# Reordering TensorE work in the chunked RWKV-7 recurrence and the start of the layer-0 output projection

A Trainium2 kernel in raw Bass, reviewed for correctness before it was run.

## The reference

~~~python
import jax, jax.numpy as jnp
from jax import lax
import numpy as np
D_MODEL = 1024
BATCH = 1
SEQ = 256
DEPTH = 2
LRU_WIDTH = 512
LRU_BLOCKS = 8
LRU_BLOCK = LRU_WIDTH // LRU_BLOCKS
LRU_C = 8.0
CONV_WIDTH = 4
RWKV_HEADS = 8
RWKV_HEAD = 64
RWKV_WIDTH = RWKV_HEADS * RWKV_HEAD
W_LORA = 64
A_LORA = 64
G_LORA = 128
LN_X_EPS = 1e-5 * RWKV_HEAD
MLSTM_HEADS = 8
MLSTM_HEAD = 128
MLSTM_WIDTH = MLSTM_HEADS * MLSTM_HEAD
MLSTM_CHUNK = 128
D_FF = 2816
N_EXPERTS = 8
TOP_K = 2
EXPERT_BLOCK = 256
RMS_EPS = 1e-6
EVEN_IN = 2 * LRU_WIDTH + 3 * RWKV_WIDTH + W_LORA + A_LORA + G_LORA
ODD_IN = 2 * MLSTM_WIDTH + 2 * MLSTM_HEADS
kernel_name = 'hybrid_rglru_rwkv7_mlstm_moe'
def rms_norm(x, w):
    x32 = x.astype(jnp.float32)
    y = x32 * lax.rsqrt(jnp.mean(x32 * x32, axis=-1, keepdims=True) + RMS_EPS)
    return y.astype(x.dtype) * w
def causal_dwconv(x, w, b):
    y = lax.conv_general_dilated(
        x, w[:, None, :].astype(x.dtype), window_strides=(1,),
        padding=[(w.shape[0] - 1, 0)],
        dimension_numbers=('NWC', 'WIO', 'NWC'),
        feature_group_count=x.shape[-1])
    return y + b
def token_shift(x):
    return jnp.pad(x, ((0, 0), (1, 0), (0, 0)))[:, :-1]
def swiglu(x, w1, w3, w2):
    return (jax.nn.silu(x @ w1) * (x @ w3)) @ w2
def linear_recurrence(a, b):
    def combine(l, r):
        return l[0] * r[0], r[0] * l[1] + r[1]
    return lax.associative_scan(combine, (a, b), axis=1)[1]
def rg_lru(xc, gate_a_w, gate_a_b, gate_x_w, gate_x_b, lam):
    B, S, _ = xc.shape
    xb = xc.reshape(B, S, LRU_BLOCKS, LRU_BLOCK)
    r = jax.nn.sigmoid(jnp.einsum('bsgi,gij->bsgj', xb, gate_a_w).reshape(B, S, LRU_WIDTH) + gate_a_b)
    i = jax.nn.sigmoid(jnp.einsum('bsgi,gij->bsgj', xb, gate_x_w).reshape(B, S, LRU_WIDTH) + gate_x_b)
    log_a = -LRU_C * r * jax.nn.softplus(-lam)
    is_first = (jnp.arange(S) == 0)[None, :, None]
    mult = jnp.where(is_first, 1.0, jnp.sqrt(-jnp.expm1(2.0 * log_a)))
    return linear_recurrence(jnp.exp(log_a), mult * i * xc)
def rwkv7_scan(r, w, k, v, kk, a):
    B, S, H, N = r.shape
    def step(state, inp):
        r_t, w_t, k_t, v_t, kk_t, a_t = inp
        sa = jnp.einsum('bhvk,bhk->bhv', state, -kk_t)
        state = (state * w_t[:, :, None, :]
                 + sa[..., None] * (kk_t * a_t)[:, :, None, :]
                 + v_t[..., None] * k_t[:, :, None, :])
        return state, jnp.einsum('bhvk,bhk->bhv', state, r_t)
    xs = tuple(jnp.moveaxis(t, 1, 0) for t in (r, w, k, v, kk, a))
    _, y = lax.scan(step, jnp.zeros((B, H, N, N), jnp.float32), xs)
    return jnp.moveaxis(y, 0, 1)
def rwkv7_mix(p_rw, shift_mu, w0, w_up, a0, a_up, g_up, k_k, k_a, r_k, ln_x_w, ln_x_b):
    B, S, _ = p_rw.shape
    p = p_rw.astype(jnp.float32)
    p = p + shift_mu * (token_shift(p) - p)
    cuts = [RWKV_WIDTH, 2 * RWKV_WIDTH, 3 * RWKV_WIDTH, 3 * RWKV_WIDTH + W_LORA,
            3 * RWKV_WIDTH + W_LORA + A_LORA]
    r, k, v, xw, xa, xg = jnp.split(p, cuts, axis=-1)
    w_log = -jax.nn.softplus(-(w0 + jnp.tanh(xw) @ w_up)) - 0.5
    decay = jnp.exp(-jnp.exp(w_log))
    a = jax.nn.sigmoid(a0 + xa @ a_up)
    g = jax.nn.sigmoid(xg) @ g_up
    def heads(t):
        return t.reshape(B, S, RWKV_HEADS, RWKV_HEAD)
    kk = heads(k * k_k)
    kk = kk / jnp.maximum(jnp.sqrt(jnp.sum(kk * kk, axis=-1, keepdims=True)), 1e-12)
    r, k, v, decay, a = heads(r), heads(k), heads(v), heads(decay), heads(a)
    k = k * (1.0 + (a - 1.0) * k_a.reshape(RWKV_HEADS, RWKV_HEAD))
    y = rwkv7_scan(r, decay, k, v, kk, a)
    mu = jnp.mean(y, axis=-1, keepdims=True)
    var = jnp.mean(jnp.square(y - mu), axis=-1, keepdims=True)
    y = ((y - mu) * lax.rsqrt(var + LN_X_EPS)).reshape(B, S, RWKV_WIDTH) * ln_x_w + ln_x_b
    bonus = jnp.sum(r * k * r_k, axis=-1, keepdims=True) * v
    y = y + bonus.reshape(B, S, RWKV_WIDTH)
    return y * g
def mlstm_chunkwise(q, k, v, ig, logf):
    B, H, S, dk = q.shape
    dv = v.shape[-1]
    L = MLSTM_CHUNK
    nc = S // L
    q = q * (dk ** -0.5)
    def chunks(t):
        return jnp.moveaxis(t.reshape(t.shape[:2] + (nc, L) + t.shape[3:]), 2, 0)
    causal = jnp.tril(jnp.ones((L, L), dtype=bool))
    def step(carry, inp):
        C, n, m = carry
        qc, kc, vc, igc, lfc = inp
        b = jnp.cumsum(lfc, axis=-1)
        dlog = jnp.where(causal, b[..., :, None] - b[..., None, :] + igc[..., None, :], -jnp.inf)
        inter = b + m[..., None]
        m_t = jnp.maximum(inter, jnp.max(dlog, axis=-1))
        dmat = jnp.exp(dlog - m_t[..., None])
        s = jnp.einsum('bhtd,bhsd->bhts', qc, kc) * dmat
        sc = jnp.exp(inter - m_t)
        num = sc[..., None] * jnp.einsum('bhtd,bhde->bhte', qc, C) + jnp.einsum('bhts,bhse->bhte', s, vc)
        den = sc * jnp.einsum('bhtd,bhd->bht', qc, n) + jnp.sum(s, axis=-1)
        h = num / jnp.maximum(jnp.abs(den), jnp.exp(-m_t))[..., None]
        b_last = b[..., -1]
        wlog = b_last[..., None] - b + igc
        m_new = jnp.maximum(b_last + m, jnp.max(wlog, axis=-1))
        wts = jnp.exp(wlog - m_new[..., None])
        dec = jnp.exp(b_last + m - m_new)
        C = dec[..., None, None] * C + jnp.einsum('bhs,bhsd,bhse->bhde', wts, kc, vc)
        n = dec[..., None] * n + jnp.einsum('bhs,bhsd->bhd', wts, kc)
        return (C, n, m_new), h
    init = (jnp.zeros((B, H, dk, dv), jnp.float32), jnp.zeros((B, H, dk), jnp.float32),
            jnp.zeros((B, H), jnp.float32))
    _, h = lax.scan(step, init, (chunks(q), chunks(k), chunks(v), chunks(ig), chunks(logf)))
    return jnp.moveaxis(h, 0, 2).reshape(B, H, S, dv)
def moe_swiglu(xn, w_router, w1, w3, w2):
    B, S, D = xn.shape
    T = B * S
    M = T * TOP_K
    xt = xn.reshape(T, D)
    logits = (xt @ w_router).astype(jnp.float32)
    top_logit, top_idx = lax.top_k(logits, TOP_K)
    gates = jax.nn.softmax(top_logit, axis=-1)
    flat_e = top_idx.reshape(-1)
    flat_tok = jnp.repeat(jnp.arange(T, dtype=jnp.int32), TOP_K)
    order = jnp.argsort(flat_e)
    sorted_e = flat_e[order]
    sorted_tok = flat_tok[order]
    sorted_g = gates.reshape(-1)[order]
    counts = jnp.bincount(flat_e, length=N_EXPERTS)
    padded = ((counts + EXPERT_BLOCK - 1) // EXPERT_BLOCK) * EXPERT_BLOCK
    start = jnp.cumsum(counts) - counts
    pend = jnp.cumsum(padded)
    pstart = pend - padded
    dest = pstart[sorted_e] + (jnp.arange(M) - start[sorted_e])
    P = ((M + EXPERT_BLOCK - 1) // EXPERT_BLOCK + N_EXPERTS) * EXPERT_BLOCK
    nblk = P // EXPERT_BLOCK
    buf = jnp.zeros((P, D), xn.dtype).at[dest].set(xt[sorted_tok])
    blk_e = jnp.clip(jnp.searchsorted(pend, jnp.arange(nblk) * EXPERT_BLOCK, side='right'),
                     0, N_EXPERTS - 1)
    def expert_block(args):
        xb, e = args
        return swiglu(xb, w1[e], w3[e], w2[e])
    yb = lax.map(expert_block, (buf.reshape(nblk, EXPERT_BLOCK, D), blk_e))
    y_slot = yb.reshape(P, D)[dest] * sorted_g[:, None].astype(xn.dtype)
    out = jnp.zeros((T, D), xn.dtype).at[sorted_tok].add(y_slot)
    return out.reshape(B, S, D)
def even_layer(x, norm_mix, w_in, conv_w, conv_b, gate_a_w, gate_a_b, gate_x_w, gate_x_b,
               lam, shift_mu, w0, w_up, a0, a_up, g_up, k_k, k_a, r_k, ln_x_w, ln_x_b,
               w_out, norm_ffn, ffn_w1, ffn_w3, ffn_w2):
    xn = rms_norm(x, norm_mix)
    p = xn @ w_in
    lru_x = p[..., :LRU_WIDTH]
    lru_gate = p[..., LRU_WIDTH:2 * LRU_WIDTH]
    p_rw = p[..., 2 * LRU_WIDTH:]
    xc = causal_dwconv(lru_x, conv_w, conv_b).astype(jnp.float32)
    h = rg_lru(xc, gate_a_w, gate_a_b, gate_x_w, gate_x_b, lam)
    y_lru = h * jax.nn.gelu(lru_gate.astype(jnp.float32), approximate=True)
    y_rw = rwkv7_mix(p_rw, shift_mu, w0, w_up, a0, a_up, g_up, k_k, k_a, r_k, ln_x_w, ln_x_b)
    y = jnp.concatenate([y_lru, y_rw], axis=-1).astype(x.dtype)
    x = x + y @ w_out
    return x + swiglu(rms_norm(x, norm_ffn), ffn_w1, ffn_w3, ffn_w2)
def odd_layer(x, norm_mix, w_in, conv_w, conv_b, wq, wk, wv, ig_b, fg_b, mh_norm_w, w_out,
              norm_ffn, router, moe_w1, moe_w3, moe_w2):
    B, S, _ = x.shape
    xn = rms_norm(x, norm_mix)
    p = xn @ w_in
    x_m = p[..., :MLSTM_WIDTH]
    z = p[..., MLSTM_WIDTH:2 * MLSTM_WIDTH]
    ig_pre = p[..., 2 * MLSTM_WIDTH:2 * MLSTM_WIDTH + MLSTM_HEADS]
    fg_pre = p[..., 2 * MLSTM_WIDTH + MLSTM_HEADS:]
    xc = jax.nn.silu(causal_dwconv(x_m, conv_w, conv_b))
    xch = xc.reshape(B, S, MLSTM_HEADS, MLSTM_HEAD)
    q = jnp.einsum('bshi,hij->bhsj', xch, wq).astype(jnp.float32)
    k = jnp.einsum('bshi,hij->bhsj', xch, wk).astype(jnp.float32)
    v = jnp.einsum('bshi,hij->bhsj', x_m.reshape(B, S, MLSTM_HEADS, MLSTM_HEAD), wv).astype(jnp.float32)
    ig = jnp.moveaxis((ig_pre + ig_b).astype(jnp.float32), 2, 1)
    logf = jnp.moveaxis(jax.nn.log_sigmoid((fg_pre + fg_b).astype(jnp.float32)), 2, 1)
    h = jnp.moveaxis(mlstm_chunkwise(q, k, v, ig, logf), 1, 2)
    h = h * lax.rsqrt(jnp.mean(h * h, axis=-1, keepdims=True) + RMS_EPS)
    h = h.reshape(B, S, MLSTM_WIDTH) * mh_norm_w
    h = jax.nn.sigmoid(z.astype(jnp.float32)) * h
    x = x + h.astype(x.dtype) @ w_out
    return x + moe_swiglu(rms_norm(x, norm_ffn), router, moe_w1, moe_w3, moe_w2)
def setup_inputs(seed: int = 0) -> dict:
    key = jax.random.key(seed)
    ks = iter(jax.random.split(key, 64))
    D = D_MODEL
    def nrm(shape, scale):
        return scale * jax.random.normal(next(ks), shape, jnp.float32)
    def gain(n):
        return 1.0 + nrm((n,), 0.05)
    u = jax.random.uniform(next(ks), (LRU_WIDTH,), jnp.float32, 0.9, 0.999)
    base = u ** (1.0 / LRU_C)
    lam = jnp.log(base) - jnp.log1p(-base)
    return {
        'x': nrm((BATCH, SEQ, D), 1.0),
        'l0_norm_mix': gain(D),
        'l0_w_in': nrm((D, EVEN_IN), D ** -0.5),
        'l0_conv_w': nrm((CONV_WIDTH, LRU_WIDTH), CONV_WIDTH ** -0.5),
        'l0_conv_b': nrm((LRU_WIDTH,), 0.02),
        'l0_gate_a_w': nrm((LRU_BLOCKS, LRU_BLOCK, LRU_BLOCK), LRU_BLOCK ** -0.5),
        'l0_gate_a_b': nrm((LRU_WIDTH,), 0.1),
        'l0_gate_x_w': nrm((LRU_BLOCKS, LRU_BLOCK, LRU_BLOCK), LRU_BLOCK ** -0.5),
        'l0_gate_x_b': nrm((LRU_WIDTH,), 0.1),
        'l0_lru_lambda': lam,
        'l0_shift_mu': jax.random.uniform(next(ks), (EVEN_IN - 2 * LRU_WIDTH,), jnp.float32),
        'l0_w0': jnp.linspace(-6.0, 1.0, RWKV_WIDTH, dtype=jnp.float32) + nrm((RWKV_WIDTH,), 0.1),
        'l0_w_up': nrm((W_LORA, RWKV_WIDTH), 0.1),
        'l0_a0': nrm((RWKV_WIDTH,), 0.1),
        'l0_a_up': nrm((A_LORA, RWKV_WIDTH), 0.1),
        'l0_g_up': nrm((G_LORA, RWKV_WIDTH), G_LORA ** -0.5),
        'l0_k_k': 0.85 + nrm((RWKV_WIDTH,), 0.05),
        'l0_k_a': gain(RWKV_WIDTH),
        'l0_r_k': nrm((RWKV_HEADS, RWKV_HEAD), 0.1),
        'l0_ln_x_w': gain(RWKV_WIDTH),
        'l0_ln_x_b': nrm((RWKV_WIDTH,), 0.02),
        'l0_w_out': nrm((LRU_WIDTH + RWKV_WIDTH, D), (LRU_WIDTH + RWKV_WIDTH) ** -0.5),
        'l0_norm_ffn': gain(D),
        'l0_ffn_w1': nrm((D, D_FF), D ** -0.5),
        'l0_ffn_w3': nrm((D, D_FF), D ** -0.5),
        'l0_ffn_w2': nrm((D_FF, D), D_FF ** -0.5),
        'l1_norm_mix': gain(D),
        'l1_w_in': nrm((D, ODD_IN), D ** -0.5),
        'l1_conv_w': nrm((CONV_WIDTH, MLSTM_WIDTH), CONV_WIDTH ** -0.5),
        'l1_conv_b': nrm((MLSTM_WIDTH,), 0.02),
        'l1_wq': nrm((MLSTM_HEADS, MLSTM_HEAD, MLSTM_HEAD), MLSTM_HEAD ** -0.5),
        'l1_wk': nrm((MLSTM_HEADS, MLSTM_HEAD, MLSTM_HEAD), MLSTM_HEAD ** -0.5),
        'l1_wv': nrm((MLSTM_HEADS, MLSTM_HEAD, MLSTM_HEAD), MLSTM_HEAD ** -0.5),
        'l1_ig_b': nrm((MLSTM_HEADS,), 0.1),
        'l1_fg_b': jnp.linspace(3.0, 6.0, MLSTM_HEADS, dtype=jnp.float32) + nrm((MLSTM_HEADS,), 0.1),
        'l1_mh_norm_w': gain(MLSTM_WIDTH),
        'l1_w_out': nrm((MLSTM_WIDTH, D), MLSTM_WIDTH ** -0.5),
        'l1_norm_ffn': gain(D),
        'l1_router': nrm((D, N_EXPERTS), D ** -0.5),
        'l1_moe_w1': nrm((N_EXPERTS, D, D_FF), D ** -0.5),
        'l1_moe_w3': nrm((N_EXPERTS, D, D_FF), D ** -0.5),
        'l1_moe_w2': nrm((N_EXPERTS, D_FF, D), D_FF ** -0.5),
        'final_norm': gain(D),
    }
def reference(x, l0_norm_mix, l0_w_in, l0_conv_w, l0_conv_b, l0_gate_a_w, l0_gate_a_b,
              l0_gate_x_w, l0_gate_x_b, l0_lru_lambda, l0_shift_mu, l0_w0, l0_w_up, l0_a0,
              l0_a_up, l0_g_up, l0_k_k, l0_k_a, l0_r_k, l0_ln_x_w, l0_ln_x_b, l0_w_out,
              l0_norm_ffn, l0_ffn_w1, l0_ffn_w3, l0_ffn_w2,
              l1_norm_mix, l1_w_in, l1_conv_w, l1_conv_b, l1_wq, l1_wk, l1_wv, l1_ig_b,
              l1_fg_b, l1_mh_norm_w, l1_w_out, l1_norm_ffn, l1_router, l1_moe_w1,
              l1_moe_w3, l1_moe_w2, final_norm):
    layer_params = [
        (l0_norm_mix, l0_w_in, l0_conv_w, l0_conv_b, l0_gate_a_w, l0_gate_a_b, l0_gate_x_w,
         l0_gate_x_b, l0_lru_lambda, l0_shift_mu, l0_w0, l0_w_up, l0_a0, l0_a_up, l0_g_up,
         l0_k_k, l0_k_a, l0_r_k, l0_ln_x_w, l0_ln_x_b, l0_w_out, l0_norm_ffn, l0_ffn_w1,
         l0_ffn_w3, l0_ffn_w2),
        (l1_norm_mix, l1_w_in, l1_conv_w, l1_conv_b, l1_wq, l1_wk, l1_wv, l1_ig_b, l1_fg_b,
         l1_mh_norm_w, l1_w_out, l1_norm_ffn, l1_router, l1_moe_w1, l1_moe_w3, l1_moe_w2),
    ]
    for layer in range(DEPTH):
        if layer % 2 == 0:
            x = even_layer(x, *layer_params[layer])
        else:
            x = odd_layer(x, *layer_params[layer])
    return rms_norm(x, final_norm)
_drawn_inputs = setup_inputs
def setup_inputs(seed=0):
    import zlib
    import numpy as np
    out = dict(_drawn_inputs(seed))
    spreads = {}
    factors = {'l1_conv_b': 3.163, 'l1_ig_b': 64.0}
    for name, (base, spread) in spreads.items():
        noise = np.random.default_rng([zlib.crc32(name.encode()), seed]).standard_normal(out[name].shape)
        drawn = base * np.exp(spread * noise) if base else spread * noise
        out[name] = __import__('jax').numpy.asarray(drawn.astype(out[name].dtype))
    for name, factor in factors.items():
        out[name] = (out[name] * factor).astype(out[name].dtype)
    return out
~~~

## The kernel before

This version passed the check below.

Parts that the change does not touch are left out, as marked.

~~~python
from contextlib import ExitStack
import numpy as np
import concourse.bass as bass
from concourse import mybir
ALU = mybir.AluOpType
ACT = mybir.ActivationFunctionType
AX = mybir.AxisListType
F32 = mybir.dt.float32
I32 = mybir.dt.int32
U32 = mybir.dt.uint32
U8 = mybir.dt.uint8
P = 128
T = 256
D = 1024
KD = D // P
CH = T // P
F = 2816
NF = F // P
RS = NF // 2
GROUPS = [(0, 4), (4, 8), (8, 11)]
E = 8
HD = 64
L = 64
NC = T // L
LV = 6
DECAY = float(np.exp(-0.5))
SLOTS = 96
PASSES = -(-T // SLOTS)
HALF = F // 2
QN = HALF // 4
NB = QN // 32
STAGES = 2 * E
UNITS = STAGES * KD
PAIRED = E * NB
USLOTS = 10
OVER_SLOTS = 6
DSLOTS = 6
GATHERS = ((0, 1), (1, 4), (4, 8))
SMALL = (1, 7)
SMALL_CAP = 64
ORDER = [7] + [SMALL.index(p) if p in SMALL else len(SMALL) + [q for q in range(1, E) if q not in SMALL].index(p) for p in range(1, E)]
VECS = {}
NV = 0
# ... lines 44 to 50 left out
EPS, MEAN_D, ONES, BLK, IDENT, BLKM, SU, FLOOR, IOTA, ROWS = [2 * (i > 0) + P * (i - (i > 0)) for i in range(10)]
MASKS, LOW, EYE = ROWS + P, ROWS + 2 * P, ROWS + 2 * P + (LV - 1) * L
MEANS, PICK = EYE + L, EYE + L + 32
TOK, QUARTER, SIDE, EVEN, ODD, SPARE6, SPARE7 = [PICK + 32 + i for i in (0, 2, 3, 4, 5, 6, 7)]
RANKS, FIRST_KEY, SHORT, CAPS = [PICK + 40 + E * i for i in range(4)]
ROWS_LAST = PICK + 40 + 4 * E
NCONST = ROWS_LAST + P
YROWS = 2 * T + 1 + P // 4 + P // 2
# ... lines 59 to 96 left out
def hybrid_rglru_rwkv7_mlstm_moe(nc, A, out):
    ctx = ExitStack()
    with ctx:
        def sb(name, shape, dt=F32):
            return ctx.enter_context(nc.sbuf_tensor(name, shape, dt))
        def sem(name):
            return ctx.enter_context(nc.semaphore(name))
        REG = RS * D
        W = sb("W", [P, 3 * REG + D])
        RA, RB, RC = 0, REG, 2 * REG
        x = sb("x", [P, KD, T])
        xn = sb("xn", [P, KD, T])
        SN = 12900
        SLOT9, PAIR4, PAIR5 = 12384, 8288, 10336
        S = sb("S", [P, SLOT9 + 8 * QN])
# ... lines 112 to 116 left out
        ps = ctx.enter_context(nc.psum_tensor("ps", [P, 8, 512], F32))
# ... lines 118 to 126 left out
        WIN_BLOCKS = [(20, 2), (12, 2), (14, 2), (8, 4), (0, 4), (16, 4), (4, 4)]
        win = []
        at = RA
        for j0, n in WIN_BLOCKS:
            win.append(view(W, at, "p (k n) -> p k n", k=KD, n=n * P))
            at += KD * n * P
        wo0 = view(W, RC, "p (k n) -> p k n", k=KD, n=D)
        small0 = W[:, RC + KD * D:RC + KD * D + 2048]
        gate_a = view(small0, 0, "p (j n) -> p j n", j=4, n=P)
# ... lines 136 to 147 left out
        AR = view(S, take(2048), "p (j c a t) -> p j c a t", j=4, c=NC, a=2, t=L)
# ... lines 149 to 158 left out
        sg = view(S, at0, "p (j t) -> p j t", j=4, t=T)
        at0 = take(4 * NC * (L + 1))
        Gp = view(S, at0, "p (j c t) -> p j c t", j=4, c=NC, t=L + 1)
        lr = view(S, at0, "p (j t) -> p j t", j=4, t=T)
        KB = RA + 2048
        Em = view(W, KB, "p (j c t) -> p j c t", j=4, c=NC, t=L)
        a_ = view(W, KB + 1024, "p (j t) -> p j t", j=4, t=T)
        kk = view(W, KB + 2048, "p (j t) -> p j t", j=4, t=T)
        tmp = view(W, KB + 3072, "p (j t) -> p j t", j=4, t=T)
        Ep = view(W, KB + 4096, "p (j c t) -> p j c t", j=4, c=NC, t=L + 1)
        XX = view(W, RA, "p (q x j t) -> p q x j t", q=4, x=2, j=4, t=L)
        NR = view(W, KB, "p (q j a t) -> p q j a t", q=4, j=4, a=2, t=L)
        RBt = view(W, KB + 2048, "p (q j t) -> p q j t", q=4, j=4, t=L)
        M = view(W, KB + 3072, "p (q j t) -> p q j t", q=4, j=4, t=L)
        Z = view(W, KB + 4096, "p (q j t) -> p q j t", q=4, j=4, t=L)
        ML = view(W, KB + 5120, "p (l q j t) -> p l q j t", l=LV - 1, q=4, j=4, t=L)
        RHS = view(W, KB + 5120, "p (c u j v) -> p c u j v", c=CH, u=2, j=4, v=HD)
# ... lines 176 to 178 left out
        ST = view(W, KB + 11264, "p (c j v) -> p c j v", c=NC - 1, j=4, v=HD)
        XB = KB + 12288
        Vt = view(W, XB, "p (c j v) -> p c j v", c=CH, j=4, v=P)
        Bt = view(W, XB + 1024, "p (c j v) -> p c j v", c=CH, j=4, v=P)
        Ktk = view(W, XB + 2048, "p (c j v) -> p c j v", c=CH, j=4, v=P)
        U = view(W, XB + 6144, "p (c u j v) -> p c u j v", c=CH, u=2, j=4, v=HD)
# ... lines 185 to 187 left out
        OMM = misc[:, 48:62]
        OKA = misc[:, 62:66]
        DSC = misc[:, 66:82].rearrange("p (j c) -> p j c", j=4)
# ... lines 191 to 232 left out
        SG = view(S, take(E * T), "p (e t) -> p e t", e=E, t=T)
        OH = view(S, take(CH * E * SLOTS), "p (c e s) -> p c e s", c=CH, e=E, s=SLOTS)
        xtok = xn[:, :, :].rearrange("p (c k) t -> p c (k t)", c=CH)
        xsc = x[:, :, :].rearrange("p (c k) t -> p c (k t)", c=CH)
        rowsel = S[:, at - CH * E * SLOTS:at - CH * E * SLOTS + E * SLOTS].rearrange("p (b s) -> p b s", s=32)
        xmv = SG[:, :, :].rearrange("p (c e) t -> p c (e t)", c=CH)
        landed, turned = SG[:, 0:3, :].rearrange("p e t -> p (e t)"), SG[:, 3:6, :].rearrange("p e t -> p (e t)")
        UN = 2 * 4 * QN
# ... lines 241 to 252 left out
        LAST = UNITS - KD
# ... lines 254 to 272 left out
        y_rows = nc.dram_tensor("y_rows", (YROWS, D), F32, kind="Internal").ap()
        m_rows = nc.dram_tensor("m_rows", (8, T), F32, kind="Internal").ap()
        x_rows = nc.dram_tensor("x_rows", (T + 1, D), F32, kind="Internal").ap()
        in_x, in_con, in_late = sem("in_x"), sem("in_con"), sem("in_late")
        in_d = [sem(f"in_d{i}") for i in range(7)]
        in_win = in_d[0:7]
        in_wo0 = sem("in_wo0")
        in_u = [sem(f"in_u{i}") for i in range(9)] + [in_late]
        in_w1, in_w3, in_w2 = in_u[0:3], in_u[3:6], in_u[6:9]
        U_BASE, D_BASE = [2] * 9 + [3], 1
# ... lines 283 to 294 left out
        lam_exp, sp4_done, lgelu = sem("lam_exp"), sem("sp4_done"), sem("lgelu")
        conv0, lgate, lgate_out, lth, lroot, y_lru = [sem(n) for n in
            ("conv0", "lgate", "lgate_out", "lth", "lroot", "y_lru")]
        ops_done, tr_done, tr_out, pair_done, pair_out, xt_init, m_raw, low_done, scaled = [sem(n) for n in
            ("ops_done", "tr_done", "tr_out", "pair_done", "pair_out", "xt_init", "m_raw", "low_done", "scaled")]
# ... lines 300 to 303 left out
        ln_mm, ln_c, ln_sq, ln_root, bonus_mm, y_rw = [sem(n) for n in
            ("ln_mm", "ln_c", "ln_sq", "ln_root", "bonus_mm", "y_rw")]
        wo_done, res_done = sem("wo_done"), sem("res_done")
        wo1_part, WP0 = kk_sq, 1
        xt_out, XT0 = kk_ready, 1
# ... lines 309 to 329 left out
        y_half, YH0 = xt_init, 1
        in_wf, WF0 = in_wo0, 16
        rr_done, RR0 = z_done, 1
        ix_done, IX0 = sp4_done, 1
        xg_done, XG0 = omm_done, 3
        ADDS = 4
# ... lines 336 to 349 left out
        def tiles(n, g):
            return (0, 2) if n == 0 and g // 2 in SMALL else (0, 1, 2)
        def hids(n, g):
            return sum(len(tiles(m, i)) for m in range(n) for i in range(STAGES)) + sum(len(tiles(n, i)) for i in range(g))
# ... lines 354 to 359 left out
        SQ = {"mix0": 0, "ffn0": 1, "mix1": 2, "ffn1": 3, "final": 4}
# ... lines 361 to 372 left out
        TURNS = [("project", i) for i in range(10)] + [("gate", i) for i in range(4)] + [("project", 10)]
        PAIRS = []
# ... lines 375 to 377 left out
        SHIFTED = (0, 1, 2, 3, 4, 7, 8)
        MIXAT = {8 + i: i for i in range(4)} | {12 + i: 4 + i for i in range(4)} | {16 + i: 8 + i for i in range(4)} | {20: 12, 21: 13}
        def half(i):
            return slice(HD * i, HD * i + HD)
        @block.sync
        def _(sp):
# ... lines 384 to 388 left out
            for b, (j0, n) in enumerate(WIN_BLOCKS):
                if b:
                    sp.dma_start(win[b], w[:, :, j0 * P:(j0 + n) * P]).then_inc(in_win[b], 16)
                if b == 1:
                    sp.dma_start(cf[:, ONES:], A["cf"][:, ONES:]).then_inc(in_late, 16)
                    sp.dma_start(small0, A["small0"]).then_inc(in_small0, 16)
            sp.dma_start(wo0, A["l0_w_out"].rearrange("(k p) n -> p k n", p=P)).then_inc(in_wo0, 16)
            def ring(w1, w3, w2, h, wait13, wait2):
                for g, (s0, s1) in enumerate(GROUPS):
# ... lines 398 to 405 left out
            f2 = A["l0_ffn_w2"].rearrange("(s p) n -> p s n", p=P)
            sp.wait_ge(y_lru, 1)
            sp.wait_ge(y_done, 4)
            for g, (s0, s1) in enumerate(GROUPS):
                sp.dma_start(w1r[:, :, s0 * P:s1 * P], f1[:, :, s0 * P:s1 * P]).then_inc(in_w1[g], 16)
                sp.dma_start(w3r[:, :, s0 * P:s1 * P], f3[:, :, s0 * P:s1 * P]).then_inc(in_w3[g], 16)
            sp.wait_ge(wo_done, 4)
            for g, (s0, s1) in enumerate(GROUPS):
                sp.dma_start(w2r[:, s0:s1, :], f2[:, s0:s1, :]).then_inc(in_w2[g], 16)
# ... lines 415 to 437 left out
            def chosen_rows(src, p, i, n):
                at = sp.snap(expert[p] * n + i, min_val=n, max_val=E * n - 1)
                return src[bass.ds(at, 1)].rearrange("u p n -> (u p) n")
            def load_u(n, u):
                p, i = divmod(u, 2 * KD)
                src = chosen_rows(u13, p, i, 2 * KD) if p else u13[u]
                sp.dma_start(w13[unit_slot(n, u)], src.rearrange("p (w q n) -> p w q n", w=2, q=4)).then_inc(in_u[unit_slot(n, u)], 16)
            def load_d(n, v):
                p, i = divmod(v, NB)
                src = chosen_rows(u2, p, i, NB) if p else u2[v]
                sp.dma_start(w2t[(PAIRED * n + v) % DSLOTS], src).then_inc(in_d[(PAIRED * n + v) % DSLOTS], 16)
# ... lines 449 to 497 left out
            load_d(0, 4)
            sp.wait_ge(wo_done, 8)
            load_d(0, 1)
            load_d(0, 2)
# ... lines 502 to 523 left out
        def _(pool):
# ... lines 525 to 536 left out
            for src, dst in ((Bm, Bs), (Kt, Ks)):
                nc.gpsimd.tensor_tensor(dst.rearrange("p j (c t) -> p (j c) t", c=NC), src[:, :, :].rearrange("p j (c t) -> p (j c) t", c=NC),
                                        DSC.rearrange("p j c -> p (j c)").unsqueeze(2).broadcast_to([P, 4 * NC, L]), ALU.mult).then_inc(scaled, 1)
            pool.wait_ge(m_raw, 2)
            for lv in range(2, LV):
# ... lines 542 to 580 left out
        def _(pe):
# ... lines 582 to 595 left out
            def project(turn):
# ... lines 597 to 602 left out
                for u in range(2):
                    for k in range(KD):
                        if i == 2 and u == 0:
                            pe.wait_ge(xn_done, k + 1)
                        ins = mm(ps[:, turn % 4, u * T:(u + 1) * T], win[b][:, k, c0 + u * P:c0 + (u + 1) * P],
                                 xn[:, k, :], k == 0, k == KD - 1)
                ins.then_inc(proj, 1)
            def lru_gate(turn):
# ... lines 611 to 616 left out
            def pair(i):
                c2, kind = divmod(i, 3)
                b0 = 4 + 2 * (i % 2)
                if i >= 2:
# ... lines 621 to 623 left out
                for j in range(4):
                    for u in range(2):
                        for par in range(2):
                            h, c = half(par), 2 * c2 + u
                            t = slice(c * L, (c + 1) * L)
                            if kind < 2:
                                ins = mm(ps[half(u), b0 + par, j * P:(j + 1) * P], (Kt, Bm)[kind][h, j, t],
                                         AR[h, j, c, :, :].rearrange("p a t -> p (a t)"), True, True)
                            else:
                                ins = mm(ps[half(u), b0 + par, j * L:(j + 1) * L], AR[h, j, c, 0, :], Bm[h, j, t], True, True)
                ins.then_inc(pair_done, 1)
            def transposed(i, src):
# ... lines 636 to 639 left out
            for half_k in range(2):
                pe.wait_ge((in_win[0], in_win2)[half_k], 16)
                for u in range(2):
                    for k in range(4 * half_k, 4 * half_k + 4):
                        pe.wait_ge(xw_done, k + 1)
                        ins = mm(ps[:, 0, u * T:(u + 1) * T], win[0][:, k, u * P:(u + 1) * P], xwa[:, k, :],
                                 k == 0 and u == 0, k == KD - 1, skip_group_check=True)
            ins.then_inc(proj, 1)
            summed_mean(0, 4, xn)
            pe.wait_ge(in_win[1], 16)
            for u in range(2):
# ... lines 651 to 699 left out
            transposed(0, v_)
            pe.wait_ge(scaled, 2)
            pe.wait_ge(pair_out, 6)
            pe.wait_ge(m_raw, 2)
            transposed(1, Bs)
            project(14)
            pe.wait_ge(tr_out, 2)
            transposed(2, Ks)
            for lv in range(1, LV):
                if lv > 1:
                    pe.wait_ge(low_done, lv - 1)
                for q in range(4):
                    if lv == 1:
                        drained((12, 13, 14, 11)[q])
                    else:
                        pe.wait_ge(xcp, 4 * (lv - 2) + q + 1)
                    for j in range(4):
                        for u in range(2):
                            ins = mm(ps[half(u), q, j * L:(j + 1) * L], ML[half(u), lv - 1, q, j, :], XX[half(u), q, 0, j, :], True, True)
                    ins.then_inc(zmm, 1)
                if lv == 1:
                    pe.wait_ge(tr_out, 6)
                for q in range(4):
                    pe.wait_ge(zcp, 4 * (lv - 1) + q + 1)
                    if lv > 1:
                        pe.wait_ge(xt_out, XT0 + 4 * (lv - 2) + q + 1)
                    for j in range(4):
                        for u in range(2):
                            ins = mm(ps[half(u), 4 + q, j * L:(j + 1) * L], XX[half(u), q, 1, j, :], Z[half(u), q, j, :], True, True)
                    ins.then_inc(xmm, 1)
            def cols(c2, j):
                return slice(c2 * T + j * L, c2 * T + (j + 1) * L)
            def values_in(c2):
                for j in range(4):
                    for u in range(2):
                        for par in range(2):
                            ins = mm(ps[half(u), par, cols(c2, j)], NR[half(u), 2 * c2 + par, j, 0, :], Vt[half(u), c2, j, half(par)],
                                     c2 == 0 and j == 0, c2 == 0 and u == 0, skip_group_check=True)
                return ins
            def values_state(c):
                c2, u = divmod(c, 2)
                for j in range(4):
                    for par in range(2):
                        mm(ps[half(par), 4 + u, cols(c2, j)], Ktk[half(u), c2, j, half(par)], Vt[half(u), c2, j, half(par)],
                           c2 == 0 and j == 0, False, skip_group_check=True)
            def values_out(u):
                for c2 in range(CH):
                    for j in range(4):
                        for par in range(2):
                            mm(ps[half(par), 6 + u, cols(c2, j)], Vt[half(u), c2, j, half(par)], NR[half(u), 2 * c2 + par, j, 1, :],
                               c2 == 0 and j == 0, False, skip_group_check=True)
            values_in(0)
            values_in(1).then_inc(nv_done, 1)
            pe.wait_ge(xcp, 4 * (LV - 1))
            for c in range(NC - 1):
                values_state(c)
            for c in range(NC):
                c2, u = divmod(c, 2)
                hu = half(u)
                if c:
                    pe.wait_ge(st_out, c)
                    for j in range(4):
                        for par in range(2):
                            h = half(par)
                            ins = mm(ps[hu, par, cols(c2, j)], AR[h, j, c, 0, :], ST[h, c - 1, j, :], False, True, skip_group_check=True)
                    ins.then_inc(nv_done, 1)
                    for j in range(4):
                        for par in range(2):
                            h = half(par)
                            mm(ps[h, 6 + u, cols(c2, j)], ST[h, c - 1, j, :], AR[h, j, c, 1, :], False, False, skip_group_check=True)
                pe.wait_ge(nv_out, 2 * c + 2)
                for par in range(2):
                    for j in range(4):
                        ins = mm(ps[hu, 2 + par, cols(c2, j)], XX[hu, 2 * c2 + par, 0, j, :], RHS[hu, c2, par, j, :], True, True)
                    ins.then_inc(u_done, 1)
                if c == 0:
                    values_out(1)
                pe.wait_ge(u_out, 2 * c + 2)
                if c < NC - 1:
                    for j in range(4):
                        for par in range(2):
                            ins = mm(ps[half(par), 4 + u, cols(c2, j)], Bt[hu, c2, j, half(par)], U[hu, c2, par, j, :], False, True, skip_group_check=True)
                    ins.then_inc(st_done, 1)
                if c == 0:
                    values_out(0)
                for j in range(4):
                    for par in range(2):
                        ins = mm(ps[half(par), 6 + u, cols(c2, j)], U[hu, c2, par, j, :], RBt[hu, 2 * c2 + par, j, :], False, True, skip_group_check=True)
                ins.then_inc(y_done, 1)
            def project_out(w, ds, ks):
                for d in ds:
                    for k in ks:
                        ins = mm(ps[:, d // 2, (d % 2) * T:(d % 2 + 1) * T], w[:, k, d * P:(d + 1) * P],
                                 xn[:, k, :], k == 0 and d % 2 == 0, k == KD - 1, skip_group_check=True)
                    if d % 2 and ks[-1] == KD - 1:
                        ins.then_inc(wo_done, 1)
                return ins
            pe.wait_ge(in_wo0, 16)
            pe.wait_ge(y_out, 2)
            for i in range(2):
                ins = mm(ps[:, 4 + i, :], con(BLKM), y0f[:, 2 * i:2 * i + 2, :].rearrange("p j t -> p (j t)"), True, True)
            ins.then_inc(ln_mm, 1)
            pe.wait_ge(y_lru, 1)
            project_out(wo0, range(0, 2), range(4))
            pe.wait_ge(ln_sq, 1)
            for i in range(2):
                ins = mm(ps[:, 4 + i, :], con(BLKM), y0f[:, 2 * i:2 * i + 2, :].rearrange("p j t -> p (j t)"), True, True)
            ins.then_inc(ln_mm, 1)
            project_out(wo0, range(2, KD), range(4))
            for i in range(2):
                pe.wait_ge(y_rw, i + 1)
                project_out(wo0, range(KD), range(4 + 2 * i, 6 + 2 * i))
            def up_unscaled(f):
                pe.wait_ge(in_w1[0], 16)
                pe.wait_ge(in_w3[0], 16)
                for k in range(KD):
                    pe.wait_ge(xw_done, KD + k + 1)
                    for a, w in enumerate((w1r, w3r)):
                        ins = mm(ps[:, 4 + f, a * T:(a + 1) * T], w[:, k, f * P:(f + 1) * P], xw0[:, k, :],
                                 k == 0 and a == 0, k == KD - 1, skip_group_check=True)
                ins.then_inc(up_done, 1)
            def up(f):
                h, s = divmod(f, RS)
                g = min(s // 4, 2)
                if s % 4 == 0:
                    pe.wait_ge(in_w1[g], 16 * (h + 1))
                    pe.wait_ge(in_w3[g], 16 * (h + 1))
                if f >= 4:
                    pe.wait_ge(hid_done, f - 3)
                for a, w in enumerate((w1r, w3r)):
                    for k in range(KD):
                        if f == 2 and a == 0:
                            pe.wait_ge(xn_done, KD + k + 1)
                        ins = mm(ps[:, 4 + f % 4, a * T:(a + 1) * T], w[:, k, s * P:(s + 1) * P], xn[:, k, :],
                                 k == 0, k == KD - 1)
                ins.then_inc(up_done, 1)
            def down(f):
                h, s = divmod(f, RS)
                if s % 4 == 0:
                    pe.wait_ge(in_w2[min(s // 4, 2)], 16 * (h + 1))
                pe.wait_ge(hid_done, f + 1)
                for d in range(KD):
                    ins = mm(ps[:, d // 2, (d % 2) * T:(d % 2 + 1) * T], w2r[:, s, d * P:(d + 1) * P], hid0[:, f % 4, :],
                             f == 0 and d % 2 == 0, f == NF - 1, skip_group_check=True)
                    if f == NF - 1 and d in (1, 3, 5):
                        ins.then_inc(down_fin, 1)
                ins.then_inc(down_done, 1)
            up_unscaled(0)
            summed_mean(1, 7, sq0)
            up_unscaled(1)
            pe.wait_ge(res_done, 8)
            pe.wait_ge(root_done, 2)
            for f in range(NF):
                if f + 2 < NF:
                    up(f + 2)
                down(f)
            def project_unscaled(i):
                for k in range(KD):
                    pe.wait_ge(xw_done, 2 * KD + k + 1)
                    for u in range(2):
                        ins = mm(ps[:, 6 + i, u * T:(u + 1) * T], wxm[:, k, (2 * i + u) * P:(2 * i + u + 1) * P], xw1[:, k, :],
                                 k == 0 and u == 0, k == KD - 1, skip_group_check=True)
                ins.then_inc(p1, 1)
            pe.wait_ge(in_xm, 32)
# ... lines 864 to 867 left out
            for k in range(KD):
                pe.wait_ge(xn_done, 2 * KD + k + 1)
                ins = mm(ps[0:40, 4, 0:T], wgt[:, k, :], xn[:, k, :], k == 0, k == KD - 1)
            ins.then_inc(gt_done, 1)
            pe.wait_ge(res_done, 16)
            for i in range(2, 8):
# ... lines 874 to 883 left out
                for u in range(2):
                    for k in range(KD):
                        ins = mm(ps[:, i % 4, u * T:(u + 1) * T], w[:, k, c0 + u * P:c0 + (u + 1) * P], xn[:, k, :], k == 0, k == KD - 1)
                ins.then_inc(p1, 1)
            pe.wait_ge(in_qkv, 16)
# ... lines 889 to 915 left out
            def weighted(h):
# ... lines 917 to 924 left out
                mm(o[:, 0:P + 1], sT[:, b, 0:P], vx[:, h, 0, :], True, True)
                mm(o[:, P + 1:2 * P + 2], sT[:, b, P:T], vx[:, h, 0, :], True, False)
                mm(o[:, P + 1:2 * P + 2], sT[:, b, T:T + P], vx[:, h, 1, :], False, True).then_inc(nd_done, 1)
            def channels(h):
                pe.wait_ge(yt_done, h + 1)
# ... lines 930 to 946 left out
            for i in range(4):
                pe.wait_ge(y1_done, 2 * i + 2)
                project_out(wo1, range(4), range(2 * i, 2 * i + 2))
                if i < 3:
                    channels(2 * i + 2)
                    channels(2 * i + 3)
                ins = project_out(wo1, range(4, KD), range(2 * i, 2 * i + 2))
                if i in (1, 2):
                    ins.then_inc(wo1_part, 1)
# ... lines 956 to 977 left out
            mm(ps[:, 0, 16:24], con(SU), rt[:, 12, :], True, True)
            mm(ps[:, 0, 24:32], con(ONES), rt[:, 12, :], True, False)
            mm(ps[:, 0, 24:32], con(SU), rt[:, 13, :], False, True).then_inc(pos_done, 1)
            pe.wait_ge(tk_out, 1)
            mm(ps[:, 4, 0:8], con(ONES), rt[:, 12, :], True, False)
            mm(ps[:, 4, 0:8], con(ONES), rt[:, 13, :], False, True).then_inc(count_done, 1)
            def gather_first(j):
                if j == 0:
# ... lines 986 to 1037 left out
            def scatter(n, e, c):
                if n == 0:
# ... lines 1040 to 1042 left out
                    for i in range(2):
                        h = half(i)
                        mm(ps[:, 2 * c + i, :], SG[h, e, c * P:(c + 1) * P], ye[h, 0:512], True, True).then_inc(m_sc, 1)
                    return
# ... lines 1047 to 1051 left out
                for i in range(2):
                    if e == E - 1 and c == 0:
                        pe.wait_ge(m_yout, yts(n) + e + i + 1)
                        pe.wait_ge(y_half, YH0 + 2 * n + i - 1)
# ... lines 1056 to 1058 left out
            def up(n, g):
                e = g // 2
                if g >= 4 and g % 2 == 0 and n:
                    pe.wait_ge(m_add, adds(n, e - 1))
                if n == 0 and g == 0:
                    pe.wait_ge(count_out, 1)
                if n == 0 and g >= 2 and g % 2 == 0:
                    pe.wait_ge(xg_done, XG0 + e)
                if n and g in (0, 2, 8):
                    pe.wait_ge(m_xg, xgs(n) + {0: 4, 2: 12, 8: 20}[g])
                before = (n, g - 1) if g else (n - 1, STAGES - 1)
                for k in range(KD):
                    u = g * KD + k
                    pe.wait_ge(in_u[unit_slot(n, u)], unit_in(n, u))
                    rows = xg_over[:, e] if n else xg[:, (e + 1) % 2]
                    if n == 0 and g == 0:
                        pe.wait_ge(m_xg, k // 2 + 1)
                    for t in tiles(n, g):
                        if k == 0 and (n or g):
                            pe.wait_ge(m_hid, hids(*before) + (tiles(*before).index(t) + 1 if t in tiles(*before) else 0))
                        for w in range(2):
# ... lines 1080 to 1082 left out
                    ins.then_inc(m_u, 1)
                    if n == 0 and g == 0 and k < 2:
                        gather_first(k + 2)
                    for e2, p in pairs_behind(g, k) if n == 0 else ():
                        down(0, e2, p)
            def down(n, e, p):
                if p == 0:
                    pe.wait_ge(m_ht, hids(n, 2 * e + 1))
                    if n or e:
                        pe.wait_ge(m_yout, yts(n) + e)
                    if n == 0 and e == 0:
                        pe.wait_ge(ix_done, IX0 + 1)
                        pe.wait_ge(sg_out, 1)
# ... lines 1096 to 1099 left out
                w2p = w2t[v % DSLOTS].rearrange("p (u n) -> p u n", u=2)
                for turn in range(2 if n == 0 and e in SMALL else 3):
                    if turn == 2 and n == 0 and e < E - 1:
                        for u in range(2):
                            h, b = divmod(2 * p + u, NB)
                            for g in range(4):
                                ins = mm(ps[32 * g:32 * g + 32, 7, 0:T], hidT[:, h, 1, 32 * b:32 * b + 32], w2p[:, u, T * g:T * (g + 1)],
                                         p == 0 and u == 0, p == NB - 1 and u == 1, skip_group_check=True)
                        continue
                    for g in range(4):
                        i, odd = divmod(g, 2)
                        u, t = (odd, 1) if turn == 2 else (turn, 2 * odd)
                        h, b = divmod(2 * p + u, NB)
                        ins = mm(ps[32 * g:32 * g + 32, 6 + turn // 2, :], hidT[:, h, t, 32 * b:32 * b + 32],
                                 w2p[:, u, 512 * i:512 * (i + 1)], p == 0 and turn != 1, p == NB - 1 and turn != 0,
                                 skip_group_check=True)
                ins.then_inc(m_d, 1)
            def first_experts():
# ... lines 1118 to 1159 left out
        def _(act):
# ... lines 1161 to 1165 left out
            A_ = nc.scalar.activation
# ... lines 1167 to 1169 left out
            act.dma_start(gb[:, :], A["gb"]).then_inc(in_late, 16)
            def norm_squares(ready, squares=xn):
                for k in range(KD):
                    ready(k)
# ... lines 1174 to 1226 left out
            def m_copy(c2):
                act.wait_ge(pair_out, 3 * c2 + 3)
                for par in range(2):
                    ins = A_(M[:, 2 * c2 + par].rearrange("p j t -> p (j t)"), ps[:, 4 + 2 * c2 + par, 0:T], ACT.Copy)
                ins.then_inc(m_raw, 1)
            m_copy(0)
# ... lines 1233 to 1258 left out
            for lv in range(1, LV):
# ... lines 1260 to 1264 left out
                if lv == 1:
                    act.wait_ge(lgact, 8)
                    A_(gelu[:, :, :], gelu[:, :, :], ACT.Gelu_apprx_tanh).then_inc(lgelu, 1)
            for c in range(NC):
                c2, u = divmod(c, 2)
                act.wait_ge(nv_done, c + 1)
                A_(RHS[half(u), c2, 0].rearrange("p j v -> p (j v)"), ps[half(u), 0, c2 * T:(c2 + 1) * T], ACT.Copy).then_inc(nv_out, 1)
                act.wait_ge(u_done, 2 * c + 1)
                A_(U[half(u), c2, 0].rearrange("p j v -> p (j v)"), ps[half(u), 2, c2 * T:(c2 + 1) * T], ACT.Copy).then_inc(u_out, 1)
            for u in range(2):
                act.wait_ge(y_done, 3 + u)
# ... lines 1276 to 1429 left out
        def _(dve):
            V = nc.vector
# ... lines 1432 to 1463 left out
            for k0, got_x in ((0, in_x), (4, in_x2)):
# ... lines 1465 to 1467 left out
                for k in ((2,), (4, 6))[k0 // 4]:
                    dve.wait_ge(sq_done, k + 2)
                    step(V.tensor_tensor(xn[:, 0:2, :], xn[:, 0:2, :], xn[:, k:k + 2, :], ALU.add))
            step(V.tensor_tensor(xn[:, 0, :], xn[:, 0, :], xn[:, 1, :], ALU.add), sum_done)
            inverse_root(0)
            raw_scaled(0)
# ... lines 1474 to 1479 left out
            shift(0)
            normed(0, "l0_norm_mix", xn)
            raw_scaled(1)
            shift(1)
# ... lines 1484 to 1491 left out
            for j in range(4):
                for c in range(NC):
                    ins = V.tensor_tensor_scan(Gp[:, j, c, 1:L + 1], con(ONES, n=L), sg[:, j, c * L:(c + 1) * L], 0.0, ALU.mult, ALU.add)
            step(ins)
            V.memset(DSC[:, :, NC - 1:NC], 0.0)
            step(V.tensor_tensor(DSC[:, :, 0:NC - 1], Gp[:, :, 0:NC - 1, L], Gp[:, :, 0:NC - 1, L // 2], ALU.subtract))
            V.tensor_tensor(DSC[:, :, 0:NC - 1], DSC[:, :, 0:NC - 1], Gp[:, :, 1:NC, L // 2], ALU.add)
            shift(2)
            dve.wait_ge(mixed, 6)
# ... lines 1501 to 1510 left out
            V.tensor_tensor(Ep[:, :, :, :].rearrange("p j c t -> p (j c) t"), Gp[:, :, :, :].rearrange("p j c t -> p (j c) t"),
                            Gp[:, :, :, L // 2:L // 2 + 1].rearrange("p j c t -> p (j c) t").broadcast_to([P, 4 * NC, L + 1]), ALU.subtract).then_inc(cum_done, 1)
            dve.wait_ge(a_done, 1)
            for j in range(4):
# ... lines 1515 to 1520 left out
            dve.wait_ge(e_done, 1)
            chunks = lambda t: t.rearrange("p j (c t) -> p j c t", c=NC)
            V.tensor_tensor(AR[:, :, :, 0, :], chunks(kk), Ep[:, :, :, 0:L], ALU.mult)
            V.tensor_tensor(AR[:, :, :, 1, :], chunks(r_), Ep[:, :, :, 1:L + 1], ALU.mult)
# ... lines 1525 to 1532 left out
            def pair(i):
                c2, kind = divmod(i, 3)
                dve.wait_ge(pair_done, i + 1)
                for par in range(2):
                    q, src = 2 * c2 + par, ps[:, 4 + 2 * (i % 2) + par, :]
                    wide = src.rearrange("p (j a t) -> p j a t", j=4, a=2)
                    narrow = src[:, 0:T].rearrange("p (j t) -> p j t", j=4)
                    if kind == 0:
                        ins = V.tensor_tensor(NR[:, q].rearrange("p j a t -> p j (a t)"), src.rearrange("p (j n) -> p j n", j=4),
                                              con(MASKS).unsqueeze(1).broadcast_to([P, 4, P]), ALU.mult)
                    elif kind == 1:
# ... lines 1544 to 1563 left out
            pair(5)
            for i, dst in enumerate((Vt, Vt, Bt, Bt)):
                dve.wait_ge(tr_done, i + 1)
                V.tensor_copy(dst[:, i % 2, :, :].rearrange("p j v -> p (j v)"), ps[:, 4 + i, :]).then_inc(tr_out, 1)
            dve.wait_ge(lgate_out, 4)
            step(V.tensor_tensor(li[:, :, :], li[:, :, :], xc0[:, :, :], ALU.mult))
            def lru(part):
# ... lines 1571 to 1584 left out
                if part == 5:
                    dve.wait_ge(lgelu, 1)
                    V.tensor_tensor(xn[:, 0:4, :], xc0[:, :, :], gelu[:, :, :], ALU.mult).then_inc(y_lru, 1)
            for lv in range(1, LV):
                for q in range(4):
# ... lines 1590 to 1595 left out
            lru(0)
            for c in range(NC):
                c2, u = divmod(c, 2)
                dve.wait_ge(nv_done, c + 1)
                V.tensor_copy(RHS[half(u), c2, 1].rearrange("p j v -> p (j v)"), ps[half(u), 1, c2 * T:(c2 + 1) * T]).then_inc(nv_out, 1)
                for piece in {0: (1,), 1: (3,), 2: (5,)}.get(c, ()):
                    lru(piece)
                dve.wait_ge(u_done, 2 * c + 2)
                V.tensor_copy(U[half(u), c2, 1].rearrange("p j v -> p (j v)"), ps[half(u), 3, c2 * T:(c2 + 1) * T]).then_inc(u_out, 1)
                if c < NC - 1:
                    new = ps[:, 4 + u, c2 * T:(c2 + 1) * T].rearrange("p (j v) -> p j v", j=4)
                    dve.wait_ge(st_done, c + 1)
# ... lines 1608 to 1619 left out
            for i in range(2):
# ... lines 1621 to 1626 left out
                step(V.tensor_tensor(y1f[:, j0, :], y1f[:, j0, :], v_[:, j0, :], ALU.add))
                V.tensor_tensor(xn[:, 4 + 2 * i:6 + 2 * i, :], y1f[:, j0, :], gate_rw[:, j0, :], ALU.mult).then_inc(y_rw, 1)
            def residual(k0, done, count, weight=None, dst=None, squares=None):
                def squares_added(k):
# ... lines 1631 to 1732 left out
            def gated(h):
                dve.wait_ge(ytr_done, h + 1)
                V.scalar_tensor_tensor(xn[:, h, :], ps[:, 4 + (h + 2) % 4, 0:T], col("l1_mh_norm_w", h), zs[:, h, :], ALU.mult, ALU.mult).then_inc(y1_done, 1)
            dve.wait_ge(z_out, 4)
            for h in range(8):
# ... lines 1738 to 2015 left out
def kernel(**inputs):
# ... lines 2017 to 2020 left out
    A = {k[3:]: nc.dram_tensor(k, v.shape, mybir.dt.from_np(v.dtype), kind="ExternalInput").ap() for k, v in arrays.items()}
    out = nc.dram_tensor("out", (T, D), F32, kind="ExternalOutput").ap()
# ... lines 2023 to 2026 left out
~~~

## The change

The change spreads the value-only matmuls of the chunk recurrence over its trips, so that TensorE has work while ScalarE and VectorE drain PSUM. `values_state` and `values_out` are issued one chunk at a time, just ahead of the chunk that needs them. The LRU half of the layer-0 output projection starts inside the last trip, as soon as its PSUM bank is free. The rest of it fills the waits of the layer-norm steps that follow.

~~~diff
--- before.py
+++ after.py
@@ -741,19 +741,27 @@
                 for j in range(4):
                     for par in range(2):
                         mm(ps[half(par), 4 + u, cols(c2, j)], Ktk[half(u), c2, j, half(par)], Vt[half(u), c2, j, half(par)],
                            c2 == 0 and j == 0, False, skip_group_check=True)
-            def values_out(u):
-                for c2 in range(CH):
-                    for j in range(4):
-                        for par in range(2):
-                            mm(ps[half(par), 6 + u, cols(c2, j)], Vt[half(u), c2, j, half(par)], NR[half(u), 2 * c2 + par, j, 1, :],
-                               c2 == 0 and j == 0, False, skip_group_check=True)
+            def values_out(c):
+                c2, u = divmod(c, 2)
+                for j in range(4):
+                    for par in range(2):
+                        mm(ps[half(par), 6 + u, cols(c2, j)], Vt[half(u), c2, j, half(par)], NR[half(u), 2 * c2 + par, j, 1, :],
+                           c2 == 0 and j == 0, False, skip_group_check=True)
+            def project_out(w, ds, ks):
+                for d in ds:
+                    for k in ks:
+                        ins = mm(ps[:, d // 2, (d % 2) * T:(d % 2 + 1) * T], w[:, k, d * P:(d + 1) * P],
+                                 xn[:, k, :], k == 0 and d % 2 == 0, k == KD - 1, skip_group_check=True)
+                    if d % 2 and ks[-1] == KD - 1:
+                        ins.then_inc(wo_done, 1)
+                return ins
             values_in(0)
             values_in(1).then_inc(nv_done, 1)
             pe.wait_ge(xcp, 4 * (LV - 1))
-            for c in range(NC - 1):
-                values_state(c)
+            values_state(0)
+            values_out(0)
             for c in range(NC):
                 c2, u = divmod(c, 2)
                 hu = half(u)
                 if c:
@@ -771,42 +779,37 @@
                 for par in range(2):
                     for j in range(4):
                         ins = mm(ps[hu, 2 + par, cols(c2, j)], XX[hu, 2 * c2 + par, 0, j, :], RHS[hu, c2, par, j, :], True, True)
                     ins.then_inc(u_done, 1)
-                if c == 0:
-                    values_out(1)
+                if c < NC - 2:
+                    values_state(c + 1)
+                if c == NC - 1:
+                    pe.wait_ge(in_wo0, 16)
+                    pe.wait_ge(y_lru, 1)
+                    project_out(wo0, range(0, 2), range(4))
                 pe.wait_ge(u_out, 2 * c + 2)
                 if c < NC - 1:
                     for j in range(4):
                         for par in range(2):
                             ins = mm(ps[half(par), 4 + u, cols(c2, j)], Bt[hu, c2, j, half(par)], U[hu, c2, par, j, :], False, True, skip_group_check=True)
                     ins.then_inc(st_done, 1)
-                if c == 0:
-                    values_out(0)
                 for j in range(4):
                     for par in range(2):
                         ins = mm(ps[half(par), 6 + u, cols(c2, j)], U[hu, c2, par, j, :], RBt[hu, 2 * c2 + par, j, :], False, True, skip_group_check=True)
                 ins.then_inc(y_done, 1)
-            def project_out(w, ds, ks):
-                for d in ds:
-                    for k in ks:
-                        ins = mm(ps[:, d // 2, (d % 2) * T:(d % 2 + 1) * T], w[:, k, d * P:(d + 1) * P],
-                                 xn[:, k, :], k == 0 and d % 2 == 0, k == KD - 1, skip_group_check=True)
-                    if d % 2 and ks[-1] == KD - 1:
-                        ins.then_inc(wo_done, 1)
-                return ins
-            pe.wait_ge(in_wo0, 16)
+                if c < NC - 1:
+                    values_out(c + 1)
+            project_out(wo0, range(2, 4), range(4))
             pe.wait_ge(y_out, 2)
             for i in range(2):
                 ins = mm(ps[:, 4 + i, :], con(BLKM), y0f[:, 2 * i:2 * i + 2, :].rearrange("p j t -> p (j t)"), True, True)
             ins.then_inc(ln_mm, 1)
-            pe.wait_ge(y_lru, 1)
-            project_out(wo0, range(0, 2), range(4))
+            project_out(wo0, range(4, 6), range(4))
             pe.wait_ge(ln_sq, 1)
             for i in range(2):
                 ins = mm(ps[:, 4 + i, :], con(BLKM), y0f[:, 2 * i:2 * i + 2, :].rearrange("p j t -> p (j t)"), True, True)
             ins.then_inc(ln_mm, 1)
-            project_out(wo0, range(2, KD), range(4))
+            project_out(wo0, range(6, KD), range(4))
             for i in range(2):
                 pe.wait_ge(y_rw, i + 1)
                 project_out(wo0, range(KD), range(4 + 2 * i, 6 + 2 * i))
             def up_unscaled(f):
~~~

## The check

The check is the build for the chip, then a run in the instruction-level simulator with its race detector on. The run must end, and the outputs must be finite and agree with the reference within bounds. The ways it can end:

A. it passes
B. a data race: two accesses to the same memory (SBUF, PSUM or DRAM) that nothing orders, a PSUM bank conflict among them
C. a semaphore race: a wait that different increments can meet, or an increment or clear that is not ordered with a wait and can change what the wait sees
D. deadlock or hang: instructions wait on each other for ever, whether the build finds the cycle, the simulator stops, or the run times out
E. NaN or inf turns up in an output or on the way
F. wrong values: finite, but they differ from the reference by more than the check allows
G. a read of memory that was never written or still holds another tile's data, or an access out of bounds
H. the build refuses the kernel: no space, an operand or instruction that the hardware rules do not allow, or a check of the builder such as low-precision accumulation
I. the chip stops the program with an error

## The review, before the run

The change touches only the TensorE stream. The risks are therefore PSUM banks reused too early, written-bits, operands now read later than before, and moved waits.

**Banks 0 and 1 (projection against recurrence).**
- In trip 3, `project_out(wo0, range(0, 2), range(4))` writes only bank 0, since `d // 2` is 0.
- The last reader of bank 0 is ScalarE's `RHS` copy for c=3. TensorE has already passed `pe.wait_ge(nv_out, 2 * c + 2)`, which is 8.
- `nv_out` receives one increment per trip from ScalarE and one from VectorE. A value of 8 therefore needs all of them, and banks 0 and 1 are both drained.
- `range(2, 4)` uses bank 1, which the same wait covers.

**Banks 2 and 3.** `range(4, 6)` and `range(6, KD)` come after the loop. By then `pe.wait_ge(u_out, 8)` has seen both `U` copies of trip 3.

**Banks 4 and 5 (`values_state`).**
- The calls are 0 before the loop, then 1 and 2 in trips 0 and 1, so all three chunks are covered.
- Chunk 1 opens bank 5 with a start at j=0. Its `Bt`/`U` matmul follows in trip 1.
- Chunk 2 writes bank 4 in trip 1, and VectorE reads bank 4 for chunk 0. Trip 1 begins with `pe.wait_ge(st_out, 1)`, which follows that read, so there is no collision.
- Chunk 2 has no start. Its columns 256–511 were cleared by chunk 0's start and not written since, so they overwrite.
- A stop on chunk 0's columns comes in between. The Trainium skill's PSUM page says a stop has no effect on the bits. `values_in(1)` after `values_in(0)` already uses the same pattern.

**Banks 6 and 7 (`values_out`).**
- The order is 0 before the loop, then c+1 at the end of trips 0, 1 and 2. Each call precedes the `ST` and `U` accumulations of its own chunk.
- Chunks 0 and 1 start banks 6 and 7. Chunks 2 and 3 write the untouched upper columns.
- ScalarE reads bank 6 after `y_done` 3. The matmuls after that point, `values_out(3)` and the trip-3 terms, go to bank 7. ScalarE reads bank 7 only after `y_done` 4.
- `values_out(0)` now touches bank 6 right after `pe.wait_ge(xcp, 4 * (LV - 1))`. That count includes the q=2 and q=3 copies of the last level, so banks 6 and 7 are drained just as bank 4 is.

**Operands read later.**
- `Vt` and `NR` are now read up to the end of trip 2, and `Ktk` up to trip 1. They lie in `W` below `RC`.
- The w1/w3 load that overwrites that region waits for `y_done` 4, which is still the last matmul of trip 3.
- `y0f` cannot sit there, because that load would overwrite it while layer norm still uses it.
- The writes of `RHS`, `U` and `ST` in these trips are all at other offsets. `RHS` overlaps `ML`, whose reads precede `nv_done`.
- The body of `lru(3)` is hidden. A scratch buffer of its own over `Vt`, `Ktk` or `NR` would be a new race. This place deserves the least trust. The 3072 free columns between `Ktk` and `U` make such an alias unnecessary.

**Deadlock.**
- `pe.wait_ge(y_lru, 1)` now precedes the `u_out` 8 wait.
- VectorE raises `y_lru` in `lru(5)` during its trip 2, before its trip-2 `U` copy. TensorE already waited for that copy with `u_out` 6.
- `lgelu` comes from ScalarE's level loop, before its chunk loop. There is no cycle.
- `in_wo0` is raised by a DMA that waits for nothing later. Its reuse as `in_wf` starts at 16, well after this point.

**Counts.**
- `y_done` 4, `st_done` 3, `u_done` 8 and `nv_done` 4 are unchanged.
- `wo_done` is raised only when `ks` ends at `KD - 1`, so the early pieces raise nothing.
- Output columns 0–7 are each covered once for k in 0..3. Starts fall on even d at k=0.

**Scope and numerics.** `project_out` is defined before its first use and stays visible for `wo1`. The terms summed are the same as before.

Chances: A 92%, B 4%, C 0.5%, D 1%, E 0.5%, F 1%, G 0.5%, H 0.3%, I 0.2%.

Forecast: A

## The result

The version failed with a data race.

~~~text
PsumBankConflict: PSUM bank conflict (core 0): PE WRITE(ps) and the earlier PE WRITE(ps) both use PSUM bank 7, partitions 0-31, and nothing orders them: the earlier instruction is PE instruction #728 and engine PE is only synchronized with PE instructions through #713. PSUM collision: two Tensor Engine matmuls from different row tiles (stationary operands at SBUF partitions 64 and 0, tiling mode 64x64) write the same PSUM bank quadrant (partitions 0-63 and 0-63) without ordering. The PE array runs different row tiles of one tiling mode concurrently; on trn2 this is NRT error 1004 (PSUM_COLLISION) at 4 or more fp32 columns per matmul and silently wrong sums at 1-2 columns. Order the two with a semaphore wait, or put them on different banks. (neuron-cc's scheduler fences such pairs, in a pass concourse does not run; Tile serializes the accesses to each PSUM bank.)
Prior Instruction I-6008 :  PE Matmult out=[dt.float32@ps_set+3776:[[4096, 64], [1, 64]]] in=[dt.float32@W_set+2230720:[[34816, 64], [1, 64]], dt.float32@W_set+2242944:[[34816, 64], [1, 64]]] start_tensor_calc=False stop_tensor_calc=False tile_size=(64, 64) tile_position=(64, 0) 
Current Instruction I-6019 :  PE Matmult out=[dt.float32@ps_set+3584:[[4096, 64], [1, 64]]] in=[dt.float32@S_set+3776:[[15200, 64], [1, 64]], dt.float32@W_set+13312:[[34816, 64], [1, 64]]] start_tensor_calc=False stop_tensor_calc=False tile_size=(64, 64) tile_position=(0, 0) 
~~~

## The repair

A later version passed the same check. Against the failing version:

~~~diff
--- before.py
+++ after.py
@@ -776,34 +776,34 @@
                             h = half(par)
                             mm(ps[h, 6 + u, cols(c2, j)], ST[h, c - 1, j, :], AR[h, j, c, 1, :], False, False, skip_group_check=True)
                 pe.wait_ge(nv_out, 2 * c + 2)
                 for par in range(2):
                     for j in range(4):
                         ins = mm(ps[hu, 2 + par, cols(c2, j)], XX[hu, 2 * c2 + par, 0, j, :], RHS[hu, c2, par, j, :], True, True)
                     ins.then_inc(u_done, 1)
                 if c < NC - 2:
                     values_state(c + 1)
+                if c < NC - 1:
+                    values_out(c + 1)
                 if c == NC - 1:
                     pe.wait_ge(in_wo0, 16)
                     pe.wait_ge(y_lru, 1)
                     project_out(wo0, range(0, 2), range(4))
                 pe.wait_ge(u_out, 2 * c + 2)
                 if c < NC - 1:
                     for j in range(4):
                         for par in range(2):
                             ins = mm(ps[half(par), 4 + u, cols(c2, j)], Bt[hu, c2, j, half(par)], U[hu, c2, par, j, :], False, True, skip_group_check=True)
                     ins.then_inc(st_done, 1)
                 for j in range(4):
                     for par in range(2):
                         ins = mm(ps[half(par), 6 + u, cols(c2, j)], U[hu, c2, par, j, :], RBt[hu, 2 * c2 + par, j, :], False, True, skip_group_check=True)
                 ins.then_inc(y_done, 1)
-                if c < NC - 1:
-                    values_out(c + 1)
             project_out(wo0, range(2, 4), range(4))
             pe.wait_ge(y_out, 2)
             for i in range(2):
                 ins = mm(ps[:, 4 + i, :], con(BLKM), y0f[:, 2 * i:2 * i + 2, :].rearrange("p j t -> p (j t)"), True, True)
             ins.then_inc(ln_mm, 1)
             project_out(wo0, range(4, 6), range(4))
             pe.wait_ge(ln_sq, 1)
             for i in range(2):
                 ins = mm(ps[:, 4 + i, :], con(BLKM), y0f[:, 2 * i:2 * i + 2, :].rearrange("p j t -> p (j t)"), True, True)
~~~

## Which parts matter

Each of these was run through the same check:

- only the part of the repair at lines 785 to 785 (from `if c == NC - 1:`) of the failing version: failed with a data race, as before
- only the part of the repair at lines 799 to 800 (from `if c < NC - 1:`) of the failing version: gave wrong values ("output 0 (1, 256, 1024): relative error 5.236e-01 (under 2e-2 is asked for); farthest at (0, 220, 580): 0.16974742710590363 for -3.217024326324463")

## Why

**Which two instructions.** The operands in the message identify both matmuls.

- I-6008 writes `ps_set+3776`. That is bank 7 (7·512 = 3584) plus 192, which is chunk 1's slice for j=3, on partitions 0–63.
  - Its operands start at partition 64 of `W` (64·34816 = 2228224), at offsets 2496 and 14720.
  - `NR` starts at 2048, and 2048 + 3·128 + 64 = 2496. `Vt` starts at 14336, and 14336 + 3·128 = 14720.
  - This is therefore `values_out(1)`, j=3, par=0, which contracts over partitions 64–127.
- I-6019 writes `ps_set+3584`, bank 7, j=0, partitions 0–63.
  - `W_set+13312` is `ST[h, 0, 0]`, since KB + 11264 = 13312.
  - This is the first `mm(ps[h, 6 + u, cols(c2, j)], ST[h, c - 1, j, :], AR[h, j, c, 1, :], ...)` of trip c=1, which contracts over partitions 0–63.

**Why they collide.** `values_out` contracts over `half(u)`, and the `ST` matmul contracts over `half(par)`. Both write `half(par)` of bank `6 + u`. For chunk 1 with par=0, row tiles 64 and 0 both write the same bank and quadrants. Issue order on TensorE does not separate two row tiles of one tiling mode.

**Why nothing orders them.** The changed code ends trip 0 with the `st_done` matmuls, then the eight `y_done` matmuls, then `values_out(1)`. Trip 1 opens with `pe.wait_ge(st_out, c)`. VectorE answers that after `dve.wait_ge(st_done, c + 1)`, so the wait proves completion only as far as the `st_done` matmul.

The count fits exactly. If that matmul is #713, the `y_done` group is #714–721 and `values_out(1)` is #722–729. Its seventh matmul, j=3 par=0, is #728. The wait on `nv_out` comes only after the `ST` matmuls.

**Why the earlier version was safe.** There, `values_out(1)` was issued before the `st_done` matmuls of trip 0, so trip 1's `st_out` wait covered it. `values_out(0)` did come after them. However, it shares its row tile with chunk 0's `U` matmuls, and within the chunk loop bank 6 first sees the other row tile in trip 2, behind `st_out` 2.

**The repair.** It is a move, and both parts are needed. `values_out(c + 1)` now stands before `pe.wait_ge(u_out, 2 * c + 2)` and so before the `st_done` matmuls. The next trip's `st_out` wait then reaches past it. This is a real ordering and does not merely silence the check, and it costs no new semaphore.

- With only the added early call, the late call remains and the race is reported as before.
- With only the late call removed, no race is reported. Chunks 1–3 then never get their value terms, and the relative error is 5.236e-01.

The repair leaves alone the changes to `values_state` and the early `project_out` pieces, and the repaired version passes with them.

**Not settled.** The same pattern exists at the start of trips 2 and 3: bank 6 with par=1, and bank 7 with par=0. This comes from reading; the tool reports only the first pair. In the run without the late call, the evidence does not separate the missing terms from the missing start on bank 7.

## On a chip

The tool message and the Trainium skill's page "PSUM — Partial Sum Buffer" both say that two row tiles of one tiling mode writing one bank and quadrant raise error 1004 at 4 or more fp32 columns, and these matmuls write 64. The harm needs the two to overlap in time. Nine TensorE matmuls and the `st_out` wait stand between the reported pair, and nothing shown says whether they overlap on a chip.

## The review in hindsight

The review was wrong, with A at 92% and B at 4%. The step that failed rests on a sentence under banks 6 and 7: "Each call precedes the `ST` and `U` accumulations of its own chunk." That sentence is true, but the review took program order on TensorE as sufficient between two TensorE writes. For the PSUM banks it checked TensorE against readers on other engines and against the written-bits, and it did not compare the row tiles of TensorE's own writes.

The printed lines held the answer. `Vt[half(u), c2, j, half(par)]` contracts over `half(u)` and `ST[h, c - 1, j, :]` over `half(par)`, while both write `half(par)` of bank `6 + u`. For chunk 1 and par=0 that is row tile 64 against row tile 0.

The next question was which wait lies between them. Only `pe.wait_ge(st_out, c)` does, and it reaches back no further than `st_done`, which the change had placed ahead of `values_out(c + 1)`. The diff also showed the old `values_out(1)` moving from before the `st_done` group to a point after it.

The checks of counts, of the projection banks and of deadlock are consistent with the repaired version passing. The place named as least trusted, the hidden body of `lru(3)`, was not the fault.

## What to carry to other kernels

When small TensorE matmuls are reordered, list for each PSUM bank and quadrant the SBUF partitions (the row tile) that each matmul contracts over. If two writers of one bank and quadrant use different row tiles of one tiling mode, program order does not separate them; a wait or an explicit drain must prove that the earlier one completed, or the two must use different banks or quadrants. A wait on another engine's semaphore proves TensorE progress only up to the matmul whose increment that engine waited for, so work moved past that matmul loses its cover. Here, moving it back in front of the signalling matmul restored the order without a new semaphore.
